# A change to a kernel

A Trainium2 kernel in raw Bass. Each change is traced through the code before it is run; then its result is given, and at the end why.

## The inputs

From the reference program:

~~~python
D_MODEL = 1024
BATCH = 1
SEQ = 256
DEPTH = 2
DEC_BATCH = 8
DEC_SEQ = 8
PAST_LEN = 2048
PAGE_SIZE = 128
N_EVEN = (DEPTH + 1) // 2
N_ODD = DEPTH // 2
RET_HEADS = 4
RET_DK = D_MODEL // 8
RET_DV = D_MODEL // 8
ML_HEADS = 4
ML_DK = D_MODEL // 8
ML_DV = D_MODEL // 8
ML_CONV = 4
HG_HEADS = 8
HG_DK = D_MODEL // 8
HG_DV = D_MODEL // 8
D_FF = 2816
N_EXPERTS = 8
TOP_K = 2
D_FF_EXPERT = 2816
RET_CHUNK = 128
ML_CHUNK = 128
HG_CHUNK = 16
ROPE_BASE = 10000.0
EPS = 1e-6
FORGET_BIAS_LO = 3.0
FORGET_BIAS_HI = 6.0
RET_W = RET_HEADS * RET_DV
ML_W = ML_HEADS * ML_DV
HG_W = HG_HEADS * HG_DV
AB_SPLITS = (RET_HEADS * RET_DK, RET_HEADS * RET_DK, RET_W, RET_W,
             ML_HEADS * ML_DK, ML_HEADS * ML_DK, ML_W, ML_W, ML_HEADS, ML_HEADS)
AB_IN = sum(AB_SPLITS)
C_SPLITS = (HG_HEADS * HG_DK, HG_HEADS * HG_DK, HG_W, HG_W)
C_IN = sum(C_SPLITS)
kernel_name = 'hybrid_retnet_mlstm_hgrn2_moe_step'
~~~

The reference program's inputs, by name, type and shape:

~~~text
x_prompt: float32 [1, 256, 1024]
x_sample: float32 [8, 8, 1024]
state_ret: float32 [1, 8, 4, 128, 128]
state_mlstm_c: float32 [1, 8, 4, 128, 128]
state_mlstm_n: float32 [1, 8, 4, 128]
state_mlstm_m: float32 [1, 8, 4]
state_conv: float32 [1, 8, 3, 1024]
state_hgrn: float32 [1, 8, 8, 128, 128]
ln_mix: float32 [2, 1024]
ln_ffn: float32 [2, 1024]
ln_final: float32 [1024]
w_in_ab: float32 [1, 1024, 4104]
b_gates_ab: float32 [1, 8]
conv_w_ab: float32 [1, 4, 1024]
conv_b_ab: float32 [1, 1024]
ret_gn: float32 [1, 512]
ml_gn: float32 [1, 512]
w_out_ab: float32 [1, 1024, 1024]
w_in_c: float32 [1, 1024, 4096]
hg_lower: float32 [2, 1024]
hg_gn: float32 [1, 1024]
w_out_c: float32 [1, 1024, 1024]
w_ffn_gate: float32 [1, 1024, 2816]
w_ffn_up: float32 [1, 1024, 2816]
w_ffn_down: float32 [1, 2816, 1024]
w_router: float32 [1, 1024, 8]
b_router: float32 [1, 8]
w_moe_gate: float32 [1, 8, 1024, 2816]
w_moe_up: float32 [1, 8, 1024, 2816]
w_moe_down: float32 [1, 8, 2816, 1024]
~~~

## The kernel

This version passes the check below. Parts that the changes do not touch are left out, as marked.

~~~python
import math
from contextlib import ExitStack
import numpy as np
import concourse.bass as bass
from concourse import mybir
F32 = mybir.dt.float32
I32 = mybir.dt.int32
F32R = mybir.dt.float32r
ALU = mybir.AluOpType
ACT = mybir.ActivationFunctionType
AX = mybir.AxisListType
P = 128
D = 1024
KD = D // P
# ... lines 15 to 19 left out
H4 = 4
HG = 8
DH = 128
# ... lines 23 to 35 left out
DSPLIT = 2
NST = 3
CH = 1024
CHW = [1024, 1024, 768]
NCH = 3
NUNIT = 35
SLOT_OF = [int(s) for s in "01230123012301230123012301230120312"]
STAGE_OF = [int(s) for s in "01234560123456012345601234560123456"]
NSPLIT = 4
NSTAGE = 7
CAP = 128
NBLOCK = 3 * NE
NZERO = 12
BIG = 1024.0
GAMMA = [1.0 - 2.0 ** (-5.0 - h) for h in range(H4)]
GROUP = {"rq": 0, "rk": 1, "rv": 2, "rg": 3, "mq": 4, "mk": 5, "mv": 6, "mo": 7}
AB_STEPS = [(w.rstrip("0123456789"), int("0" + w.lstrip("abcdefghijklmnopqrstuvwxyz_"))) for w in """
    rq gates rk rope0 rope1 columns rv score0 score1 mq0 mq1 along weigh0 mq2 along weigh1 conv0 center0 conv1
    silu0 mq3 along state0 wh wl wh state1 conv2 wl score2 conv3 silu1 mk0 mk1 silu2 wh silu3 score3 weigh2 mk2
    along weigh3 silu4 wl state2 conv4 mv0 conv5 mk3 along state3 conv6 wh silu5 shift4 wh mv1 wl silu6 mv2 mv3
# ... lines 56 to 62 stand in the diff
    f0 wh wl wh ms f1 forget0 f2 wh f3 ln0 wl forget1 forget2 forget3 q0 q1 wh wl scan0 q2 q3 f4 xa0 da1 f5 xa1
    pa0 wh wl la0 da2 la1 pa1 xa2 wl da3 pa2 xa3 rt f6 la2 f7 wh pa3 da4 da5 xa4 la3 la4 xa5 pa4 forget4 wl da6
    q4 forget5 sig1 pa5 forget6 la5 q5 xa6 la6 wh pa6 forget7 ln1 da7 scan1 xa7 q6 q7 wl la7 pa7 silu1 end0
    xend0 kend0 v0 xb0 v1 pb0 wh db1 wh xb1 wl lb0 turn0 lb1 v2 la8 v3 db2 pb1 v4 wl wh xb2 wl out0 v5 v6 pb2
# ... lines 67 to 74 stand in the diff
for _name, _width in (("ident", P), ("ones", P), ("inv_d", P), ("eps", 1), ("pick", 16), ("center", P),
                      ("cos", NT), ("sin", NT), ("decay", H4 * 320), ("qdec", H4 * SMP), ("kdec", 3 * H4),
                      ("mmask", 192), ("reset", NT), ("minrow", NT), ("level", 7 * P),
                      ("bmask", NB), ("hmask", NB // 2), ("rowbase", 3 * NE), ("tri", P), ("tie", 64), ("slot", CAP)):
    CONST[_name] = (_at, _width)
    _at += _width
NCONST = _at
NFIRST = CONST["pick"][0]
PRM = {}
_at = 0
for _name, _rows in (("ln_mix", 16), ("ln_ffn", 16), ("conv_w", 32), ("conv_b", 8),
                     ("ret_gn", 4), ("ml_gn", 4), ("hg_lower", 16), ("hg_gn", 8)):
    PRM[_name] = _at
    _at += _rows
NPRM = _at
def constants():
    c = np.zeros((P, NCONST), np.float32)
    def put(name, value):
        a, w = CONST[name]
        value = np.asarray(value, np.float64).reshape(len(value), w)
# ... lines 95 to 109 left out
    scale = DH ** -0.5
# ... lines 111 to 116 left out
    for h, g in enumerate(GAMMA):
        decay[:, h, :TP] = np.where(t >= s, g ** np.maximum(t - s, 0), 0) * scale
        decay[:SMP, h, TP:] = np.where(same, g ** np.maximum(t8 - s8, 0), 0) * scale
        qdec[:, h, :] = (g ** (np.arange(SMP) % TS + 1.0))[None, :] * scale
# ... lines 121 to 149 left out
def trunk_kernel(nc, A, O):
    with ExitStack() as ctx:
# ... lines 152 to 154 left out
        def S(name):
            if name not in sems:
                sems[name] = ctx.enter_context(nc.semaphore(name))
            return sems[name]
# ... lines 159 to 164 left out
        AT_RING, AT_HT, AT_ARENA = 0, RING, RING + KD * NT
# ... lines 166 to 205 left out
        OR = region(17696, KD, NT)
# ... lines 207 to 209 left out
        HEADS = ((0, 1, 2, 3, 4, 5), (6, 7))
        SQH = {"hn0": [region(NT * u, NT) for u in range(KD)],
               "hn1": [region(5120 + NT * u, NT) for u in range(KD)]}
# ... lines 213 to 216 left out
        OH = region(0, KD, NT)
# ... lines 218 to 228 left out
        HH = parts("h_hi", AT_HT, KD, NT)
        HL_A, HL_C, HL_O = parts("h_lo_a", AT_ARENA + 22064, KD, NT), parts("h_lo_c", AT_ARENA + 15616, KD, NT), \
# ... lines 231 to 241 left out
        WH = [parts(f"w_hi_{i}", at, UNIT) for i, at in enumerate(SLOT_AT)]
        WL = [parts(f"w_lo_{i}", at + UNIT, UNIT) for i, at in enumerate(SLOT_AT)]
# ... lines 244 to 317 left out
        RTOK = sb("RTOK", [P, 3])
# ... lines 319 to 334 left out
        plan = [(kind, c, half) for kind, order in (("ab", AB_ORDER), ("oab", range(2)), ("ffn", range(NFC)),
# ... lines 336 to 341 left out
        def unit_view(n, buffers):
# ... lines 343 to 346 left out
            return w[:, 0:UNIT].rearrange("p (k n) -> p k n", n=512 if kind == "ab" and plan[n][1] in WIDE else 256)
# ... lines 348 to 360 left out
        def after_fill(eng, name):
            kind, n = ticket[name]
            eng.wait_ge(filled[kind], n + 1)
        def after_empty(eng, name):
            kind, n = ticket[name]
            eng.wait_ge(emptied[kind], n + 1)
# ... lines 367 to 378 left out
        def _(pe):
            mm = nc.tensor.matmul
            part = {"act": "act", "dve": "dve", "tile": "act"}
            def open_bank(kind, ahead=0):
                kind = part[kind]
# ... lines 384 to 389 left out
            def close_bank(kind, ins, name):
                kind = part[kind]
# ... lines 392 to 450 left out
            def group_tiles(src, c, ready):
                for half in range(2):
                    key = ("ab", c, half)
                    w = need_unit(*key)
                    for j in range(4):
# ... lines 456 to 462 left out
                        if half == 1:
                            close_bank("act", ins, ("ab", c, j))
# ... lines 465 to 467 left out
                    else:
                        used_unit(key, "act", ("ab", c, 3))
            def group_tokens(src, c, tag):
                for half in range(2):
                    key = ("ab", c, half)
# ... lines 473 to 500 left out
            def center(u):
# ... lines 502 to 506 left out
                ins = mm(b[:, 0:NT], C("center"), OR[:, u, :], start=True, stop=True)
                close_bank("act", ins, ("cen", u))
            def head_variances(tag, g):
                b = open_bank("act")
                for n, u in enumerate(HEADS[g]):
                    if tag == "hn0":
                        after_empty(pe, ("cen", u))
                    else:
                        pe.wait_ge(S("hn1_squares"), u + 1)
                    ins = mm(b[0:KD, 0:NT], C("pick")[:, KD - 1 - n:2 * KD - 1 - n], SQH[tag][u],
                             start=(n == 0), stop=(n == len(HEADS[g]) - 1))
                close_bank("act", ins, (tag, "var", g))
            def head_scale(tag, u):
                g = 0 if u in HEADS[0] else 1
                pe.wait_ge(S(tag + "_scales"), g + 1)
                b = open_bank("dve" if g == 0 else "act")
                ins = mm(b[:, 0:NT], spread_row(HEADS[g].index(u)), rows[:, g, :], start=True, stop=True)
                close_bank("dve" if g == 0 else "act", ins, (tag, "scale", u))
# ... lines 525 to 547 left out
            HA = (HH, HL_A)
# ... lines 549 to 586 left out
            def state_prompt(layer, u):
# ... lines 588 to 597 left out
                close_bank("act", ins, ("sp", layer, u))
# ... lines 599 to 645 left out
            def piece_along(piece):
                if open_tile:
                    tile, after = open_tile.pop()
                    woven(tile, piece)
                    after()
# ... lines 651 to 653 left out
            for n, (name, u) in enumerate(AB_STEPS):
# ... lines 655 to 658 left out
                elif name in ("mq", "mk", "mo", "rg"):
                    key = ("ab", GROUP[name], u // 2)
                    tile = tile_parts(need_unit(*key), u % 2 * P, HA, "act", ("ab", GROUP[name], u), KD)
                    def tile_done(key=key, name=("ab", GROUP[name], u)):
# ... lines 663 to 670 left out
                elif name == "mv":
                    key = ("ab", GROUP[name], u // 3)
# ... lines 673 to 685 left out
                    turn_keys(0, u)
                elif name == "weigh":
                    piece_along(outputs(0, u, PB[:, u % 2, :], lambda: after_empty(pe, ("sc", 0, u)), QE[:, u % 2, :]))
                elif name == "state":
                    along = bool(open_tile)
                    if not along:
                        state_prompt(0, u)
                    piece_along(state_samples(0, u))
                    if along:
                        state_prompt(0, u)
                elif name == "center":
                    center(u)
                elif name == "var":
                    head_variances("hn0", u)
                elif name == "mix":
                    head_scale("hn0", u)
                elif name == "conv_out":
                    conv_rows()
                elif name == "n_out":
                    pe.wait_ge(S("n_out"), 1)
# ... lines 706 to 712 stand in the diff
                b = [open_bank("dve", j) for j in range(2)]
                for k in range(KD):
                    if k == HEADS[1][0]:
                        for u in HEADS[1]:
                            head_scale(heads, u)
                    pe.wait_ge(S(out), k + 1)
                    for j in range(2):
                        ins = product3(b[j][:, 0:NT], [x[:, k, j * P:(j + 1) * P] for x in w], [x[:, k, :] for x in src],
                                       k == 0, k == KD - 1)
                        if k == KD - 1:
                            close_bank("dve", ins, (kind, j))
                used_unit((kind, 0, 0), "dve", (kind, 1))
                add = mean_squares(tag)
                for k in range(2, KD):
                    if k % 2 == 0:
                        w = need_unit(kind, k // 4, k % 4 // 2)
                    gemm_tile(w, k % 2 * P, src, "dve", (kind, k), KD)
                    add(k - 2)
                    if k % 2:
                        used_unit((kind, k // 4, k % 4 // 2), "dve", (kind, k))
                return add
            part.update(act="tail_act", dve="tail_dve")
            add = projection_out("oab", HA, "n1", "hn0")
# ... lines 736 to 763 left out
            HC = (HH, HL_C)
# ... lines 765 to 783 left out
            def level_scores(s, j):
                L = LV[s][j % 2]
                pe.wait_ge(S(f"level_mul{s}"), 8 - j)
                if j == 7:
# ... lines 788 to 790 left out
                    close_bank("dve", ins, ("lv", s, j))
                    return
                for h in range(0, 4, 2):
# ... lines 794 to 799 left out
                    close_bank("dve", ins, ("lv", s, j, h) if h == 0 or j < 3 else ("lv", s, j))
                if j < 3:
# ... lines 802 to 804 left out
                    close_bank("dve", ins, ("lv", s, j))
            part.update(tile="tail_dve")
            for n, (name, u) in enumerate(C_STEPS):
# ... lines 808 to 820 left out
                elif name == "varc":
                    head_variances("hn1", u)
                elif name == "mixc":
                    head_scale("hn1", u)
                elif name == "ms":
                    add(KD - 2)
                    add(KD - 1)
                elif name == "rt":
                    token_roots("n2")
                elif name == "v":
                    key = ("c", 4 + u // 6, u // 3 % 2)
                    token_block(need_unit(*key), HC, key, ("V", 1, u // 6), u % 3)
                elif name in ("la", "lb"):
                    if u == 0:
                        same_scores("ab".index(name[1]))
                    else:
                        level_scores("ab".index(name[1]), 8 - u)
                elif name == "turn":
                    pe.wait_ge(S("hgrn_kend"), u // 4 + 1)
                    turn_keys(1, u)
                elif name == "out":
                    after_empty(pe, (("V", 1, u // 4), u % 4 // 2, 2))
                    piece_along(outputs(1, u, PH[:, u, :], lambda: after_empty(pe, ("lv", u // 4, 0)), Q[:, u, TP:NT]))
                elif name == "state":
# ... lines 845 to 851 stand in the diff
            for k in range(KD):
                if k == 4:
                    add(KD - 2)
                    add(KD - 1)
                pe.wait_ge(S("n3_value"), k + 1)
                ins = mm(b[0:NE, 0:NT], wrt[:, k, :], U_R[:, k, :], start=(k == 0), stop=(k == KD - 1))
                if k < CREDIT:
                    ins.then_inc(S("unit_used"), 1)
            close_bank("dve", ins, "logit_rows")
            token_roots("n3")
            pe.wait_ge(S("logits_ready"), 1)
            b = open_bank("dve")
            for i, (t0, tn) in enumerate(BLK):
                ins = nc.tensor.transpose(b[0:tn, i * NE:(i + 1) * NE], LGT[:, t0:t0 + tn], ident[0:NE, 0:NE])
            close_bank("dve", ins, "logits")
            for i, (t0, tn) in enumerate(BLK):
                for g in range(2):
                    b = open_bank("act")
                    for k in range(4):
                        ins = nc.tensor.transpose(b[0:tn, k * P:(k + 1) * P], U_R[:, 4 * g + k, t0:t0 + tn], ident)
# ... lines 872 to 908 left out
            def expert_round(it, last):
                def gate_or_up(kind, c, q):
# ... lines 911 to 918 left out
                    wh, wl = [w[SLOT_OF[p]][:, 0:unit_size(p)].rearrange("p (k n) -> p k n", n=CHW[c]) for w in (WH, WL)]
                    for j in range(2):
                        k = 2 * q + j
                        for g, at in bank_columns(c):
                            out = banks[(0 if kind == "g" else 2) + g][:, 0:at.stop - at.start]
                            ins = product3(out, (XGH[:, k, :], XGL[:, k, :]), (wh[:, j, at], wl[:, j, at]),
# ... lines 925 to 932 left out
                def down(c, r):
# ... lines 934 to 939 left out
                    wh, wl = [w[SLOT_OF[p]][:, :].rearrange("p (j n) -> p j n", n=D) for w in (WH, WL)]
                    for j in range(2):
                        ff = slice(AT_AT[c] + (2 * r + j) * P, AT_AT[c] + (2 * r + j + 1) * P)
                        for g in range(2):
                            at = slice(g * 512, (g + 1) * 512)
                            ins = product3(banks[4 + g][:, :], (ATH[:, ff], ATL[:, ff]), (wh[:, j, at], wl[:, j, at]),
# ... lines 946 to 977 left out
        def _(sp):
            x_p = A["x_prompt"][0].rearrange("(i p) d -> p i d", p=P)
            x_s = A["x_sample"].rearrange("b t d -> (b t) d")
            sp.dma_start(XN[:, 0:2, :], x_p).then_inc(S("x_in"), 16)
            sp.dma_start(XN[0:SMP, 2, :], x_s).then_inc(S("x_in"), 16)
            def load_dense(n):
                if n >= DSTAGE:
                    sp.wait_ge(S("dense_split"), n - DSTAGE + 1)
# ... lines 986 to 988 left out
                if key == "ffn":
                    at = slice(c * FC + half * P, c * FC + half * P + P)
                    sp.dma_start(v[:, :, 0:P], w_fg[:, :, at]).then_inc(sem, 16)
                    sp.dma_start(v[:, :, P:2 * P], w_fu[:, :, at]).then_inc(sem, 16)
                elif key == "fd":
                    src = w_fd[:, half * (FT // 2):(half + 1) * (FT // 2), c * P:(c + 1) * P]
                    sp.dma_start(v[:, 0:5, :], src[:, 0:5, :]).then_inc(sem, 16)
                    sp.dma_start(v[:, 5:11, :], src[:, 5:11, :]).then_inc(sem, 16)
                elif key == "ab" and c in WIDE:
                    for k in range(4 * half, 4 * half + 4, 2):
                        src = w_ab[:, k:k + 2, c * 512:(c + 1) * 512]
                        sp.dma_start(v[:, k - 4 * half:k - 4 * half + 2, :], src).then_inc(sem, 16)
                else:
                    at = slice(c * 512 + half * 256, c * 512 + (half + 1) * 256)
                    src = {"ab": w_ab, "oab": w_oab, "c": w_c, "oc": w_oc}[key][:, :, at]
                    sp.dma_start(v[:, 0:4, :], src[:, 0:4, :]).then_inc(sem, 16)
                    sp.dma_start(v[:, 4:8, :], src[:, 4:8, :]).then_inc(sem, 16)
            for n in range(NDENSE):
                load_dense(n)
                piece = n - place[("ffn", 2, 0)]
                if 0 <= piece < NZERO:
                    sp.wait_ge(S("zero"), 1)
                    flat = XD[CAP:(NBLOCK + 1) * CAP, :].rearrange("(p b) (r d) -> p (b r) d", p=P, d=256)
                    size = 4 * NBLOCK // NZERO
                    sp.dma_start(flat[:, piece * size:(piece + 1) * size, :], ZERO[:, :].unsqueeze(1).to_broadcast(
# ... lines 1014 to 1017 left out
            def load_unit(e, p):
# ... lines 1019 to 1021 left out
                if kind == "d":
                    v = stage.rearrange("p (j n) -> p j n", n=D)
                    for j in range(2):
                        k = c * CH // P + 2 * q + j
                        src = wd[:, bass.ds(e, 1), k:k + 1, :].rearrange("p o k n -> p (o k) n")
                        sp.dma_start(v[:, j:j + 1, :], src).then_inc(sem, 16)
                else:
                    n = CHW[c]
                    v = stage[:, 0:2 * n].rearrange("p (k n) -> p k n", n=n)
                    for j in range(2):
# ... lines 1032 to 1034 left out
                        sp.dma_start(v[:, j:j + 1, :], src).then_inc(sem, 16)
            def load_expert(e, done):
                for p in range(NU):
                    before = p - distance(STAGE_OF, p)
                    if done is not None:
                        sp.wait_ge(S("unit_split"), done + (before + 1))
                    elif before >= 0:
                        sp.wait_ge(S("unit_split"), before + 1)
                    load_unit(e, p)
            for i in range(NST):
                sp.wait_ge(S(f"state_out_{i}"), 16 * len(range(i, KD, NST)) * 2)
            after_fill(sp, ("oc", KD - 1))
            load_expert(0, None)
            sp.wait_ge(S("rounds_known"), 1)
            rounds = sp.value_load(NIT[0:1, 0:1], min_val=NE, max_val=3 * NE)
            final = sp.value_load(NIT[0:1, 1:2], min_val=NE - 1, max_val=3 * NE - 1)
            sp.wait_ge(S("rows_sent"), 16 * 6)
            with sp.Fori(1, rounds) as it:
                e = it & (NE - 1)
                sp.compute_val(e)
                sp.wait_ge(S("xg_full"), it * 2)
                sp.dma_start(XS, XDN[:, bass.ds(it, 1), :].rearrange("p o d -> p (o d)")).then_inc(S("xs_in"), 16)
                load_expert(e, it * NU)
            sp.wait_ge(S("rows_written"), rounds * 16 + 16 * NZERO)
            sp.dma_start(FETCH[:, 0:2], XD[0:P, 0:2]).then_inc(S("second_written"), 16)
            sp.wait_ge(S("xg_full"), rounds * 2)
            sp.wait_ge(S("unit_split"), final * NU + turn_of[("d", 1, 3)])
            gain = A["ln_final"].rearrange("(o d) -> o d", o=1).to_broadcast([P, D])
            sp.dma_start(GAIN, gain).then_inc(S("gain_in"), 16)
            y_p = O["y_prompt"][0].rearrange("(i p) d -> p i d", p=P)
            y_s = O["y_sample"].rearrange("b t d -> (b t) d")
            for i in range(3):
                sp.wait_ge(S("y_rows"), i + 1)
                if i < 2:
                    sp.dma_start(y_p[:, i:i + 1, :], YN[:, i:i + 1, :]).then_inc(S("y_out"), 16)
                else:
                    sp.dma_start(y_s, YN[0:SMP, 2, :]).then_inc(S("y_out"), 16)
            sp.wait_ge(S("y_out"), 48)
        @block.scalar
        def _(act):
# ... lines 1075 to 1080 left out
            def take(name):
                after_fill(act, name)
# ... lines 1083 to 1100 left out
            def split_dense():
# ... lines 1102 to 1107 left out
                fn(unit_flat(n, DWH), unit_flat(n, DST), ACT.Copy).then_inc(S("dense_hi"), 1)
            def high_of(tag, src, k, hi):
                act.wait_ge(S(tag + "_value"), k + 1)
                fn(hi[:, k, :], src[:, k, :], ACT.Copy).then_inc(S(tag + "_hi"), 1)
            def high(tag, src):
                for k in range(KD):
                    high_of(tag, src, k, HH)
# ... lines 1115 to 1131 left out
            fn(RS[:, :], RS[:, :], ACT.Sqrt, scale=1.0 / D, bias=C("eps")).then_inc(S("token_roots"), 1)
            free(fn(prm[:, :], take("prm")[:, 0:NPRM], ACT.Copy))
            split_dense()
            high("n0", OR)
            b = take("carry")
            act.wait_ge(S("history_zero"), 1)
            fn(CARRY.rearrange("p k n -> p (k n)"), b[:, 0:192], ACT.Copy)
            free(fn(NS0, b[:, 192:224], ACT.Copy))
            split_dense()
            act.wait_ge(S("wgate_in"), 16)
            fn(WGH[:, :, :], wgate[:, :, :], ACT.Copy).then_inc(S("wgate_hi"), 1)
# ... lines 1143 to 1149 left out
            def conv_in(k):
# ... lines 1151 to 1155 left out
                fn(seqs[:, :, 0:3], CARRY[:, k, :].rearrange("p (b j) -> p b j", j=3), ACT.Copy)
                b = take(("ab", 4 + k // 4, k % 4))
                fn(row[:, 3:SX], b[:, 0:TP], ACT.Copy)
                free(fn(seqs[:, :, 3:3 + TS], b[:, TP:NT].rearrange("p (b t) -> p b t", t=TS), ACT.Copy))
            def gate_rows():
# ... lines 1161 to 1165 left out
                n = step(fn(L_R, T_R, ACT.Exp, scale=-1.0))
# ... lines 1167 to 1171 left out
            def columns():
                b = take("cols")
                for i, (t0, tn) in enumerate(BLK):
                    ins = fn(SRC[0:tn, i].rearrange("p r h -> p (r h)"), b[0:tn, 8 * i:8 * i + 8], ACT.Copy)
                free(ins)
            def conv_rows():
                for g in range(2):
                    free(fn(CO[:, g * 512:(g + 1) * 512], take(("conv_out", g))[0:27, :], ACT.Copy))
                after_empty(act, ("conv_out", 1))
                act.dma_start(O["conv_p"][0, 0], CO[0:3, :]).then_inc(S("stores"), 16)
                act.dma_start(O["conv_s"][0].rearrange("b j c -> (b j) c"), CO[3:27, :]).then_inc(S("stores"), 16)
            def keys(layer, u, scale):
                b = take(("kn", layer, u))
                for i, (t0, tn) in enumerate(BLK):
                    dst, src = KN[0:tn, u % 2, i, :], b[0:tn, i * P:(i + 1) * P]
                    ins = fn(dst, src, ACT.Copy) if scale is None else fn(dst, src, ACT.Copy, scale=scale(i, tn))
                free(ins)
            def prompt_state(layer, u):
                b = take(("sp", layer, u))
                if u + 8 * layer >= 2:
                    act.wait_ge(S(f"sp_stored_{u % 2}"), 16 * ((u + 8 * layer) // 2))
                ins = fn(SPO[:, u % 2, :], b[:, 0:DH], ACT.Copy)
                if layer == 0 and u >= H4:
                    ins = fn(NRAW[:, u - H4, :], b[:, DH:DH + 9], ACT.Copy)
                free(ins)
                out = O["hg_p"] if layer else O["ret_p"] if u < H4 else O["mc_p"]
                after_empty(act, ("sp", layer, u))
                act.dma_start(out[0, 0, u if layer else u % H4], SPO[:, u % 2, :]).then_inc(S(f"sp_stored_{u % 2}"), 16)
            kdec = C("kdec").rearrange("p (i h) -> p i h", h=H4)
# ... lines 1201 to 1211 stand in the diff
                free(fn(SQH["hn0"][u], b[:, 0:NT], ACT.Square))
            def shift(u):
                b = take(("em", u))
                if u >= H4 + 2:
                    after_empty(act, ("den", u - 2))
                free(fn(EM[:, u % 2, :], b[:, 0:NT], ACT.Exp, scale=-1.0))
                after_empty(act, ("bc", u))
                h = u - H4
                fn(WB[:, 0:TP], WB[:, 0:TP], ACT.Exp, bias=SRC[:, 0, 0, h:h + 1])
                fn(WB[:, TP:384], WB[:, TP:384], ACT.Exp, bias=SRC[:, 1, 0, h:h + 1])
                fn(WB[0:SMP, 384:448], WB[0:SMP, 384:448], ACT.Exp,
                   bias=SRC[0:SMP, 2, 0, h:h + 1]).then_inc(S("w_exp"), 1)
            for name, u in AB_STEPS:
                if name in ("rq", "rk"):
                    split_dense()
                    for h in range(4):
                        if h == 3:
                            split_dense()
                        free(fn((Q, K)[GROUP[name]][:, h, :], take(("ab", GROUP[name], h))[:, 0:NT], ACT.Copy))
                elif name == "rv":
                    split_dense()
                    split_dense()
                elif name in ("mq", "mk", "mo", "rg"):
                    if name in ("mq", "mk"):
                        conv_in(4 * (GROUP[name] - 4) + u)
                    elif name == "mo":
                        free(fn(G[:, H4 + u, :], take(("ab", 7, u))[:, 0:NT], ACT.Sigmoid))
                    else:
                        free(fn(G[:, u, :], take(("ab", 3, u))[:, 0:NT], ACT.Silu))
                elif name == "wh":
                    split_dense()
                elif name == "gates":
                    gate_rows()
                elif name == "columns":
                    columns()
                elif name == "silu":
                    conv_silu(u)
                elif name == "shift":
                    shift(u)
                elif name == "score":
                    if u >= 2:
                        after_fill(act, ("ss", 0, u - 2, 1))
                    if u < H4:
                        keys(0, u, lambda i, tn: kdec[0:tn, i, u:u + 1])
                    else:
                        keys(0, u, lambda i, tn: SRC[0:tn, i, 1, u - H4:u - H4 + 1])
                elif name == "state":
                    prompt_state(0, u)
                elif name == "center":
# ... lines 1261 to 1266 stand in the diff
                    free(fn(NTO[:, :], take("n_out")[0:36, 0:P], ACT.Copy))
            after_empty(act, "n_out")
            act.dma_start(O["mn_s"][0].rearrange("b h k -> (b h) k"), NTO[0:32, :]).then_inc(S("stores"), 16)
            act.dma_start(O["mn_p"][0, 0], NTO[32:36, :]).then_inc(S("stores"), 16)
            act.dma_start(O["mm_s"][0].rearrange("b h -> h b"),
                          MT_R[:, TP:NT].rearrange("h (b t) -> h b t", t=TS)[:, :, TS - 1:TS].rearrange("h b o -> h (b o)"),
                          allow_slow_non_contiguous=True).then_inc(S("stores"), 16)
            act.dma_start(O["mm_p"][0].rearrange("b h -> h b"), MT_R[:, TP - 1:TP],
                          allow_slow_non_contiguous=True).then_inc(S("stores"), 16)
            def projected_out(kind, tag, src=None, hi=None):
                for u in range(4):
                    split_dense()
                    for k in (2 * u, 2 * u + 1):
                        squares(tag, lambda k: after_empty(act, (kind, k)), (k,))
                        if hi is not None:
                            high_of(tag, src, k, hi)
            after_fill(act, ("ab", 3, 3))
            mixed("hn0", "mix0", OR, lambda u: act.wait_ge(S("gated0"), u + 1) if u < H4 else
                  after_empty(act, ("hn0", "scale", u)))
# ... lines 1286 to 1289 left out
            for f in range(FT + 1):
                if f > 0:
                    after_empty(act, ("fu", f - 1))
                    fn(FTH[:, f - 1, :], SG[:, (f - 1) % NSG, :], ACT.Copy).then_inc(S("ff_hi"), 1)
# ... lines 1294 to 1297 left out
            for k in range(KD):
# ... lines 1299 to 1301 left out
                high_of("n2", U_C, k, HH)
# ... lines 1303 to 1308 left out
            for name, u in C_STEPS:
# ... lines 1310 to 1315 left out
                elif name == "rt":
                    b = take(("n2", "rt"))
                    fn(RTOK[:, 0:2], b[:, 0:2], ACT.Copy)
                    free(fn(RTOK[0:SMP, 2:3], b[0:SMP, 2:3], ACT.Copy))
                elif name == "wh":
# ... lines 1321 to 1329 left out
                    fn(Q[:, 4:8, :], Q[:, 4:8, :], ACT.Silu).then_inc(S("q_silu"), 1)
                elif name == "silug":
                    after_empty(act, ("c", "g", 4 * u + 3))
                    at = slice(4 * u, 4 * u + 4)
                    fn(GC[:, at, :], GC[:, at, :], ACT.Silu).then_inc(S("g_silu"), 1)
                elif name in ("xa", "xb"):
                    level_exps("ab".index(name[1]), 7 - u)
                elif name == "xend":
                    act.wait_ge(S("end_diff"), u + 1)
                    at = slice(4 * u, 4 * u + 4)
                    fn(LV[u][1][:, :, :], LV[u][1][:, :, :], ACT.Exp).then_inc(S("end_exp"), 1)
                    fn(ES[:, at, :], CUM[:, at, TP:NT], ACT.Exp).then_inc(S("end_exp"), 1)
                elif name == "turn":
                    if u >= 2:
                        after_fill(act, ("ss", 1, u - 2, 1))
                    keys(1, u, None)
                elif name == "out":
                    free(fn(OH[:, u, :], take(("num", 1, u))[:, 0:NT], ACT.Copy))
                elif name == "sq":
                    after_empty(act, ("num", 1, u))
# ... lines 1350 to 1355 stand in the diff
            mixed("hn1", "mix1", OH, lambda u: after_empty(act, ("hn1", "scale", u)))
            projected_out("oc", "n3")
            root("n3")
            b = take(("n3", "rt"))
            fn(RTOK[:, 0:2], b[:, 0:2], ACT.Copy)
            free(fn(RTOK[0:SMP, 2:3], b[0:SMP, 2:3], ACT.Copy))
            after_empty(act, ("n3", "rt"))
            for i, (t0, tn) in enumerate(BLK):
                for g in range(2):
                    free(fn(HN[0:tn, i, g * 512:(g + 1) * 512], take(("hn", i, g))[0:tn, :], ACT.Copy,
                            scale=RTOK[0:tn, i:i + 1]))
            act.wait_ge(S("router_diff"), 1)
            fn(GATE[:, :, :], GATE[:, :, :], ACT.Exp).then_inc(S("router_exp"), 1)
            def split_high(done, p, k):
                s = STAGE_OF[p]
                act.wait_ge(stage_landed[s], k * (32 * stage_uses[s]) + 32 * (STAGE_OF[:p].count(s) + 1))
                act.wait_ge(S("unit_used"), done + (p - distance(SLOT_OF, p) + 1 + CREDIT))
                fn(WH[SLOT_OF[p]][:, 0:unit_size(p)], STAGE[:, s, 0:unit_size(p)], ACT.Copy).then_inc(S("unit_hi"), 1)
            def tokens_high(k, g, first):
                act.wait_ge(S("xg_full"), k + g + 1)
                hi = XGH[:, 4 * g:4 * g + 4, :].rearrange("p k n -> p (k n)")
                fn(hi, banks[first + g][:, :], ACT.Copy).then_inc(S("xg_high"), 1)
# ... lines 1378 to 1387 left out
            def expert_round(it, last):
# ... lines 1389 to 1397 left out
                def turned(c):
                    act.wait_ge(S("t_full"), it * NCH + c + 1)
                    for g, at in bank_columns(c):
                        ins = fn(ATH[:, AT_AT[c] + at.start:AT_AT[c] + at.stop], banks[6 + g][:, 0:at.stop - at.start], ACT.Copy)
                    ins.then_inc(S("at_hi"), 1)
                for p in range(NU):
# ... lines 1404 to 1410 left out
                    if p == NU - 1 and last:
# ... lines 1412 to 1414 left out
                        fn(YS[:, 0:512], banks[4][:, :], ACT.Copy).then_inc(S("last_rows"), 1)
                    elif p == NU - 1:
                        act.wait_ge(S("unit_used"), it * NU + CREDIT + NU)
                        act.wait_ge(S("rows_written"), it * 16 + 16 * (NZERO + 1))
                        for g in range(2):
                            ins = fn(YS[:, g * 512:(g + 1) * 512], banks[4 + g][:, :], ACT.Copy)
# ... lines 1421 to 1434 left out
            for i, (t0, tn) in enumerate(BLK):
# ... lines 1436 to 1438 left out
                fn(SS[0:tn, i:i + 1], SS[0:tn, i:i + 1], ACT.Sqrt, scale=1.0 / D, bias=C("eps", tn)).then_inc(
# ... lines 1440 to 1444 left out
        def _(dve):
# ... lines 1446 to 1452 left out
            def take(name):
                after_fill(dve, name)
                kind, n = ticket[name]
                assert kind in ("dve", "tail_dve") or "scale" in name
# ... lines 1457 to 1475 left out
            def low(tag, k, src, lo, hi=HH):
                dve.wait_ge(S(tag + "_hi"), k + 1)
                v.tensor_tensor(lo[:, k, :], src[:, k, :], hi[:, k, :].bitcast(F32), ALU.subtract).then_inc(
                    S(tag + "_h"), 1)
# ... lines 1480 to 1499 left out
            scale = take("n0_scale")
            for k in range(KD + 1):
                if k < KD:
                    ins = v.scalar_tensor_tensor(out=OR[:, k, :], in0=xT[:, k, :], scalar=prow("ln_mix", k),
                                                 in1=scale[:, 0:NT], op0=ALU.mult, op1=ALU.mult)
# ... lines 1505 to 1507 left out
                if k > 0:
                    low("n0", k - 1, OR, HL_A)
# ... lines 1510 to 1536 left out
            def conv(k):
                cw = lambda j: prow("conv_w", j * KD + k)
                after_empty(dve, ("ab", 4 + k // 4, k % 4))
# ... lines 1540 to 1549 left out
            def rope(r):
                X4 = (Q, K)[r][:, 0:H4, :]
                after_empty(dve, ("ab", r, 3))
# ... lines 1553 to 1561 left out
            def new_states(layer, u, scale):
                slot = ST[:, u % NST]
                dve.wait_ge(S(f"state_in_{layer}_{u % NST}"), 16 * (u // NST + 1))
                for g in range(2):
                    b = take(("ss", layer, u, g))
                    for s in range(4):
                        q = 4 * g + s
                        ins = v.scalar_tensor_tensor(out=slot[:, q, :], in0=slot[:, q, :], scalar=scale(q),
# ... lines 1570 to 1606 left out
            def weighed(u):
                b = take(("num", 0, u))
                free(v.tensor_copy(OR[:, u, :], b[:, 0:NT]))
# ... lines 1610 to 1615 left out
            def finish(u):
                after_empty(dve, ("den", u))
                step(v.reciprocal(rsq[:, :], rsq[:, :]))
                step(v.tensor_tensor(OR[:, u, :], OR[:, u, :], rsq[:, :], ALU.mult))
                after_empty(dve, ("ab", 7, u - H4))
                v.tensor_tensor(OR[:, u, :], OR[:, u, :], G[:, u, :], ALU.mult).then_inc(S("o_mlstm"), 1)
            def head_reciprocals(tag, g):
                after_empty(dve, (tag, "var", g))
                v.reciprocal(HS[:, g, :], HS[:, g, :]).then_inc(S(tag + "_scales"), 1)
            def scaled_head(src, tag, u):
                b = take((tag, "scale", u))
                if tag == "hn0" and u >= H4:
                    free(v.scalar_tensor_tensor(out=src[:, u, :], in0=b[:, 0:NT], scalar=prow("ml_gn", u - H4),
                                                in1=src[:, u, :], op0=ALU.mult, op1=ALU.mult))
                else:
                    free(v.tensor_tensor(src[:, u, :], src[:, u, :], b[:, 0:NT], ALU.mult))
            def mlstm_state(u):
                new_states(0, u, lambda q: MDEC[:, u % 2, q:q + 1])
                after_empty(dve, ("sp", 0, u))
# ... lines 1635 to 1638 left out
                if u == KD - 1:
                    ins.then_inc(S("n_out"), 1)
            for name, u in AB_STEPS:
# ... lines 1642 to 1654 left out
                elif name == "wl":
# ... lines 1656 to 1663 left out
                    rope(u)
                elif name == "conv":
                    conv(u)
                elif name == "shift":
                    shift(u)
                elif name == "score":
                    if u >= 2:
                        after_fill(dve, ("num" if u < H4 + 2 else "den", *((0,) if u < H4 + 2 else ()), u - 2))
                    if u < H4:
                        ret_score(u)
                    else:
                        mlstm_score(u)
                elif name == "weigh":
                    weighed(u)
                elif name == "finish":
                    finish(u)
                elif name == "state":
                    if u < H4:
                        new_states(0, u, lambda q: GAMMA[u] ** TS)
                    else:
# ... lines 1684 to 1689 stand in the diff
                elif name == "gate":
                    after_empty(dve, ("hn0", "scale", u))
                    after_empty(dve, ("ab", 3, u))
# ... lines 1693 to 1707 stand in the diff
                    add_to_x((kind, k), k)
                    after_empty(dve, (kind, k))
                    gained(tag, row, k, dst)
                    if k > 0 and lo is not None:
                        low(tag, k - 1, dst, lo, hi)
                    if k % 2:
                        split_dense()
                if lo is not None:
                    low(tag, KD - 1, dst, lo, hi)
                scale_of(tag)
            bound = prm[:, PRM["hg_lower"]:PRM["hg_lower"] + 16].rearrange("p (a b) -> p a b", b=8)
            step(v.tensor_tensor(LBT[:, 2, :], bound[:, 0, :], bound[:, 1, :], ALU.max))
            v.tensor_tensor(LBT[:, 0, :], bound[:, 0, :], LBT[:, 2, :], ALU.subtract)
            v.tensor_tensor(LBT[:, 1, :], bound[:, 1, :], LBT[:, 2, :], ALU.subtract).then_inc(S("lb_max"), 1)
            mix(OR, "hn0", "mix0", HL_A)
            dve.wait_ge(S("lb_exp"), 1)
            step(v.tensor_tensor(LBT[:, 2, :], LBT[:, 0, :], LBT[:, 1, :], ALU.add))
            step(v.reciprocal(LBT[:, 2, :], LBT[:, 2, :]))
            step(v.tensor_tensor(LB, LBT[:, 1, :], LBT[:, 2, :], ALU.mult))
            step(v.tensor_scalar(OMLB, LB, -1.0, 1.0, ALU.mult, ALU.add))
# ... lines 1728 to 1746 left out
            for k in range(KD):
# ... lines 1748 to 1754 left out
                if k > 0:
                    low("n2", k - 1, U_C, HL_C)
                split_dense()
            low("n2", KD - 1, U_C, HL_C)
# ... lines 1759 to 1779 left out
            def level_scores(s, j):
                if j == 7:
                    b = take(("lv", s, j))
                    free(v.tensor_copy(PH[:, 4 * s:4 * s + 4, P:TP], b[:, :].rearrange("p (h n) -> p h n", n=P)))
                    return
                after_empty(dve, ("lv", s, j + 1) if j < 6 else ("diag", s, "s"))
                mask = level[:, j, :].bitcast(mybir.dt.uint32).unsqueeze(1).to_broadcast([P, 2, P])
                for h in range(0, 4, 2):
                    b = take(("lv", s, j, h) if h == 0 or j < 3 else ("lv", s, j))
# ... lines 1789 to 1792 left out
                if j < 3:
                    b = take(("lv", s, j))
# ... lines 1795 to 1809 left out
            for name, u in C_STEPS:
                if name in C_GROUP:
                    b = take(("c", name, u))
                    if name == "g" and u < 4:
                        after_fill(dve, ("lv", 0, 0))
                    dst = {"f": K, "q": Q, "g": GC}[name]
                    free(v.tensor_tensor(dst[:, u, :], b[:, 0:NT], rsq[:, :], ALU.mult))
                elif name == "wl":
# ... lines 1818 to 1834 left out
                elif name in ("pa", "pb"):
                    s = "ab".index(name[1])
                    dve.wait_ge(S("q_silu"), 4 + s)
                    level_products(s, 7 - u)
                elif name in ("da", "db"):
                    s = "ab".index(name[1])
                    if u > 1:
                        after_fill(dve, ("lv", s, 9 - u))
                    level_differences(s, 7 - u)
                elif name in ("la", "lb"):
                    s = "ab".index(name[1])
                    if u == 0:
                        same_scores(s)
                    else:
                        level_scores(s, 8 - u)
                elif name == "end":
                    at = slice(4 * u, 4 * u + 4)
                    end = LV[u][1]
                    after_fill(dve, ("lv", u, 1))
                    v.tensor_tensor(end[:, :, 0:TP], CUM[:, at, TP - 1:TP].to_broadcast([P, 4, TP]), CUM[:, at, 0:TP],
                                    ALU.subtract)
                    cs = CUM[:, at, TP:NT].rearrange("p h (b t) -> p h b t", t=TS)
                    v.tensor_tensor(end[:, :, TP:NT].rearrange("p h (b t) -> p h b t", t=TS),
                                    cs[:, :, :, TS - 1:TS].to_broadcast([P, 4, NB, TS]), cs,
                                    ALU.subtract).then_inc(S("end_diff"), 1)
                elif name == "kend":
                    at = slice(4 * u, 4 * u + 4)
                    dve.wait_ge(S("end_exp"), 2 * u + 2)
                    v.tensor_tensor(K[:, at, :], K[:, at, :], LV[u][1][:, :, :], ALU.mult).then_inc(S("hgrn_kend"), 1)
                    v.tensor_tensor(Q[:, at, TP:NT], Q[:, at, TP:NT], ES[:, at, :], ALU.mult).then_inc(S("qe1"), 1)
                elif name == "state":
                    dec = ES[:, u, :].rearrange("p (b t) -> p b t", t=TS)[:, :, TS - 1]
# ... lines 1867 to 1872 stand in the diff
                elif name == "gate":
                    dve.wait_ge(S("hn1_squares"), u + 1)
                    dve.wait_ge(S("g_silu"), u // 4 + 1)
                    v.scalar_tensor_tensor(out=OH[:, u, :], in0=OH[:, u, :], scalar=prow("hg_gn", u), in1=GC[:, u, :],
                                           op0=ALU.mult, op1=ALU.mult).then_inc(S("gated1"), 1)
            after_fill(dve, ("lv", 1, 0))
            mix(OH, "hn1", "mix1", HL_O)
            v.memset(HN[SMP:P, 2, :], 0.0)
            v.memset(ONE[SMP:P, 2, :], 0.0)
            projected_out("oc", "n3", 8, U_R)
            b = take("logit_rows")
            dve.wait_ge(S("router_in"), 32)
            free(v.tensor_tensor(LGT, b[0:NE, 0:NT], rsq[0:NE, :], ALU.mult))
            after_empty(dve, "logit_rows")
            v.tensor_scalar(LGT, LGT, brt[:, 0:1], None, ALU.add).then_inc(S("logits_ready"), 1)
            step(v.memset(LG[:, :, :], 0.0))
            b = take("logits")
            v.tensor_copy(LG[:, 0:2, :], b[:, 0:16].rearrange("p (i e) -> p i e", e=NE))
            free(v.tensor_copy(LG[0:SMP, 2, :], b[0:SMP, 16:24]))
            after_empty(dve, "logits")
# ... lines 1893 to 2039 left out
        def _(pool):
# ... lines 2041 to 2058 left out
            def spread(layer, u):
                if u >= 1:
                    after_fill(pool, ("ss", layer, u - 1, 1))
# ... lines 2062 to 2075 left out
            def conv_tail(k):
                after_empty(pool, ("ab", 4 + k // 4, k % 4))
# ... lines 2078 to 2100 left out
            after_fill(pool, ("fd", KD - 1))
# ... lines 2102 to 2154 left out
~~~

## The check

Each version is built for the chip and then run in the instruction-level simulator with its race detector on. The run must end, and the outputs must be finite and agree with the reference within bounds. A version can fail by a data race, a semaphore race, a deadlock, NaN or inf, wrong values, a read of memory that it has not written, or a refusal by the build. The simulator fills memory that was never written with NaN and refuses most reads of bytes that still belong to an earlier tile. The race detector takes semaphore waits and drains, with what follows from them, as order. Queue order serves between TensorE's matmuls and transposes, except in the row-tile case below; on another engine it does not order a compute instruction's write after an earlier compute instruction's read, whatever the distance. It also counts as data races, when nothing orders them, two engines on one PSUM bank and 32-partition quadrant, reads included; two matmuls from different row tiles of one tiling mode into one bank and quadrant; and two Pool instructions in which different Q7 cores both read or both write the same 16 partitions, the cores being counted from each operand's start partition. A wait on an engine's compute instruction covers its earlier compute instructions. Most reads of SBUF or PSUM bytes last written under another tensor's name are refused, padding included.

## Change 1, to the kernel above

~~~diff
--- before.py
+++ after.py
@@ -56,7 +56,8 @@
     conv7 center1 silu7 wl mv4 score4 mv5 mo0 weigh4 wh shift5 mo1 along state4 wl score5 wh center2 wl mo2
     finish4 weigh5 finish5 center3 center4 conv_out rg0 along state5 center5 var0 root0 shift6 score6 mo3 weigh6
     mix0 mix1 wh mix2 gate0 wl wh wl rg1 shift7 finish6 score7 mix3 gate1 rg2 along state6 rg3 along weigh7
-    center6 finish7 state7 center7 mix4 wh gate2 gate3 n_out mix5 wl
+    center6 finish7 state7 center7 mix4 wh mix5 part0 part1 var1 gate2 gate3 root1 part2 part3 n_out part4 part5
+    wl
 """.split()]
 C_GROUP = {"f": 2, "q": 0, "g": 6}
 C_STEPS = [(w.rstrip("0123456789"), int("0" + w.lstrip("abcdefghijklmnopqrstuvwxyz_"))) for w in """
@@ -67,8 +68,8 @@
     lb2 db3 state0 turn1 v7 xb3 lb3 sq0 v8 wh pb3 out1 wl v9 turn2 db4 out2 sq1 db5 xb4 lb4 state1 v10 state2
     pb4 db6 xb5 g0 lb5 turn3 sq2 xb6 wh v11 pb5 out3 wh wl pb6 sq3 lb6 wl g1 db7 xb7 g2 pb7 g3 lb7 end1 state3
     xend1 wh g4 lb8 kend1 g5 wh wl turn4 turn5 silug0 out4 wl sq4 gate0 out5 sq5 varc0 rootc0 state4 g6 gate1
-    gate2 mixc0 g7 gate3 state5 turn6 turn7 out6 mixc1 mixc2 mixc3 out7 state6 wl sq6 gate4 gate5 mixc4 sq7
-    gate6 mixc5 wh silug1 gate7 state7
+    gate2 mixc0 g7 gate3 state5 silug1 turn6 turn7 out6 mixc1 mixc2 mixc3 sq6 out7 state6 part0 part1 wl gate4
+    gate5 mixc4 sq7 mixc5 part2 part3 varc1 gate6 gate7 rootc1 wh part4 part5 state7
 """.split()]
 CONST = {}
 _at = 0
@@ -706,7 +707,6 @@
                     b = open_bank("act")
                     ins = nc.tensor.transpose(b[0:36, 0:P], NOUT, ident)
                     close_bank("act", ins, "n_out")
-            head_variances("hn0", 1)
             def projection_out(kind, src, tag, heads):
                 out = {"oab": "mix0_h", "oc": "mix1_h"}[kind]
                 w = need_unit(kind, 0, 0)
@@ -845,7 +845,6 @@
                     after_empty(pe, (("V", 1, u // 4), u % 4 // 2, 2))
                     state_prompt(1, u)
                     piece_along(state_samples(1, u))
-            head_variances("hn1", 1)
             add = projection_out("oc", (HH, HL_O), "n3", "hn1")
             pe.wait_ge(S("router_in"), 32)
             b = open_bank("dve")
@@ -1201,11 +1200,11 @@
             def head_roots(tag, g):
                 free(fn(HS[:, g, :], take((tag, "var", g))[0:KD, 0:NT], ACT.Sqrt, bias=C("eps", KD)))
             def mixed(tag, out, src, after):
-                for u in range(KD):
-                    if u == 2:
-                        head_roots(tag, 1)
-                    after(u)
-                    fn(HH[:, u, :], src[:, u, :], ACT.Copy).then_inc(S(out + "_hi"), 1)
+                for u in HEADS[1]:
+                    part_high(out, u, src, after)
+            def part_high(out, u, src, after):
+                after(u)
+                fn(HH[:, u, :], src[:, u, :], ACT.Copy).then_inc(S(out + "_hi"), 1)
             def centered(u):
                 b = take(("cen", u))
                 fn(OR[:, u, :], b[:, 0:NT], ACT.Copy)
@@ -1261,6 +1260,10 @@
                     centered(u)
                 elif name == "root":
                     head_roots("hn0", u)
+                elif name == "part":
+                    after_fill(act, ("ab", 3, 3))
+                    part_high("mix0", u, OR, lambda u: act.wait_ge(S("gated0"), u + 1) if u < H4 else
+                              after_empty(act, ("hn0", "scale", u)))
                 elif name == "conv_out":
                     conv_rows()
                 elif name == "n_out":
@@ -1350,6 +1353,9 @@
                     fn(SQH["hn1"][u], OH[:, u, :], ACT.Square).then_inc(S("hn1_squares"), 1)
                 elif name == "rootc":
                     head_roots("hn1", u)
+                elif name == "part":
+                    after_fill(act, ("c", "g", 7))
+                    part_high("mix1", u, OH, lambda u: after_empty(act, ("hn1", "scale", u)))
                 elif name == "state":
                     prompt_state(1, u)
             after_fill(act, ("c", "g", 7))
@@ -1684,6 +1690,8 @@
                         mlstm_state(u)
                 elif name == "root":
                     head_reciprocals("hn0", u)
+                elif name == "part":
+                    low("mix0", u, OR, HL_A)
                 elif name == "mix":
                     after_empty(dve, ("cen", u))
                     scaled_head(OR, "hn0", u)
@@ -1693,15 +1701,12 @@
                     v.scalar_tensor_tensor(out=OR[:, u, :], in0=OR[:, u, :], scalar=prow("ret_gn", u), in1=G[:, u, :],
                                            op0=ALU.mult, op1=ALU.mult).then_inc(S("gated0"), 1)
             def mix(src, tag, out, lo):
-                for u in range(KD):
-                    if u == 2:
-                        head_reciprocals(tag, 1)
-                    if u in HEADS[1]:
-                        if tag == "hn1":
-                            dve.wait_ge(S("gated1"), u + 1)
-                        else:
-                            after_empty(dve, ("cen", u))
-                        scaled_head(src, tag, u)
+                for u in HEADS[1]:
+                    if tag == "hn1":
+                        dve.wait_ge(S("gated1"), u + 1)
+                    else:
+                        after_empty(dve, ("cen", u))
+                    scaled_head(src, tag, u)
                     low(out, u, src, lo)
             def projected_out(kind, tag, row, dst, lo=None, hi=None):
                 for k in range(KD):
@@ -1867,6 +1872,9 @@
                     new_states(1, u, lambda q: dec[:, q:q + 1])
                 elif name == "rootc":
                     head_reciprocals("hn1", u)
+                elif name == "part":
+                    after_fill(dve, ("lv", 1, 0))
+                    low("mix1", u, OH, HL_O)
                 elif name == "mixc":
                     dve.wait_ge(S("gated1"), u + 1)
                     scaled_head(OH, "hn1", u)
~~~

### Trace

1. The hunks, in order.
- `AB_STEPS` tail: `mix5` moves ahead of `gate2`; `part0..5`, `var1` and `root1` are added; `n_out` now stands after `part3`.
- `C_STEPS` tail: `silug1` and `sq6` move earlier; `wh` moves after `rootc1`; `part0..5`, `varc1` and `rootc1` are added; `gate6 gate7` follow `varc1`.
- TensorE: both post-loop calls `head_variances(...,1)` go ("act" banks).
- ScalarE: `mixed` covers only `HEADS[1]`, without roots; new `part_high` writes `HH[:, u, :]` and increments `mix0_hi` or `mix1_hi`; new `part` branches in both loops.
- VectorE: `part` branches call `low`, writing `HL_A` or `HL_O`; `mix` covers only heads 6 and 7, without reciprocals.

2. Does each removed call have exactly one replacement? `var1` reaches `head_variances("hn0", u)`, and `varc1` reaches the "hn1" form. `root1` and `rootc1` reach `head_roots(…,1)` on ScalarE and `head_reciprocals(…,1)` on VectorE. So `hn0_scales` and `hn1_scales` still rise to 2, once per layer. The word "part1" parses to ("part", 1). VectorE compares names with tuples such as `("pa", "pb")`, so "part" does not match them.

3. Counts of `mix0_hi`: `part0..5` give 1..6, then `mixed` gives 7 and 8 for u = 6, 7. `low` waits `k + 1`, in the same order 0..7 on VectorE. `mix0_h` is incremented once per `low`, and TensorE waits `k + 1` in `projection_out`. First trip 1, middle trip u = 4 at 5, last at 8. The mix1 counts are the same.

4. Bank order. "act" in layer 0: TensorE issues center7, var1, n_out; ScalarE takes center7, root1, n_out. They agree. In layer 1 TensorE issues num 7, state6, varc1, state7; ScalarE takes out7, state6, rootc1, state7. "dve" order: mix4, mix5 on both engines, and mixc4, mixc5 on both. The moved variance keeps its bank kind: its old place preceded the first `part.update(act="tail_act", …)`, and its second old place followed it, as now.

5. Can the layer-0 tail deadlock? ScalarE `part0` and `part1` need `gated0` 1 and 2, from gate0 and gate1, far earlier. VectorE `part0` and `part1` then pass. TensorE `var1` needs `("cen", 6)` and `("cen", 7)` emptied, which ScalarE did at center6 and center7. ScalarE `root1` takes it. VectorE runs gate2, gate3, then `root1`, waiting only for ScalarE's `root1`. ScalarE `part2`/`part3` need `gated0` 3 and 4, already issued before VectorE's `root1`. `n_out` needs state7 on VectorE, already passed. `part4`/`part5` need scales 4 and 5 emptied at mix4 and mix5. No cycle. Heads 6 and 7 are scaled by TensorE at k = 6, after `mix0_h` reaches 6, which the parts supply.

6. Are `HH` and `HL_A` still being read by TensorE in layer 0? They are the `HA` operands until the last rg tile. rg3 is woven by the `along` before weigh7, and `part` has `after_fill(act, ("ab", 3, 3))`. VectorE's `low` writes `HL_A` only after `mix0_hi`, so it inherits that order. `HL_A` stays under its own name. `OR[:, u, :]` is final: for u < 4 after the gate, for 4 and 5 after the scale. This closes.

7. `HS[:, 1, :]` and the row 0 that TensorE reads for mix5 lie in different free columns. In layer 1, `rootc1` overwrites it after `take` of varc1, a TensorE instruction later than the hn0 scale matmuls, which closes the write after read.

8. Layer 1, early `silug1`: `after_empty(act, ("c", "g", 7))` waits for VectorE's g7. VectorE reaches g7 after mixc0, which needs its own gate0, rootc0 and TensorE's mixc0. The g7 tile on TensorE precedes the ScalarE wait and needs nothing after it on ScalarE. `gate4` still waits `g_silu` 2. Early `sq6` waits `("num", 1, 6)`, its own producer; sq4 likewise precedes out5. Squares count: sq6 gives 7, sq7 gives 8.

9. Layer-1 waits: `part0` on ScalarE follows state6 and needs scale 0 emptied, done at mixc0; `part1` needs mixc1. VectorE `part0` follows its state6 and mixc3. TensorE mixc4, mixc5, varc1 need two free "dve" banks, one free "act" bank and `hn1_squares` 7, 8. Could VectorE's `wl` wait for the late `wh`? Counting printed C words gives 16 `wh` and 16 `wl`, the last `wl` ahead of the last `wh`. If they pair, VectorE sits at `wl` while ScalarE needs parts 0..3 (scales 0..3, all emptied), sq7 and varc1. TensorE then needs two "dve" banks without VectorE; `projection_out` already opens two at once. So `rootc1` and `wh` proceed. No cycle. Then gate6, gate7 and `rootc1` on VectorE pass; part4 and part5 need mixc4 and mixc5, both before. state7 comes last on all.

10. Early `HH` writes in layer 1: `after_fill(act, ("c", "g", 7))` is the last `HC` reader, and v11 comes before it. `OH[:, u, :]` is gated and scaled before each part: gate4, gate5 precede mixc4, mixc5.

11. Early `HL_O` writes, before state7. Its offset is in left-out lines. The branch waits `after_fill(dve, ("lv", 1, 0))`, and `low` waits `mix1_hi`, whose ScalarE producer follows out7's `take`. Thus every level matmul, out6 and out7, turn7 and kend1 (through `hgrn_kend` and the turn) are ordered before the write. What remains unfinished includes state7: its key, value and `ES` reads. Whether `HL_O` shares bytes with those cannot be read off; the printed guard names only the levels. No fault is shown.

12. Operands: `part_high` is an SBUF copy, `low` the existing subtract; no new shape or memory. The variance matmuls keep their bank kinds. For VectorE write-after-read, `low` writes bytes whose earlier reads are covered through ScalarE's semaphore.

13. Weighing: counts, bank orders and waits close. The riskiest access is `low("mix1", u, OH, HL_O)` before state7, closed as far as printed by `after_fill(dve, ("lv", 1, 0))` and the `mix1_hi` wait. The forecast is a pass, with the hidden placement of `HL_O` as the residual risk.

Verdict before the run: it passes the check (chance of passing: 77 in 100).

### Result

The version failed with a semaphore race.

~~~text
SemaphoreRace: DVE (I-10215) increments semaphore 115:emptied_by_tail_act from 31 to 32 and is not ordered after Activation (I-8163)'s wait for it >= 31, which can be met by Activation (I-8161) (incremented it to 31) and also by this update: on hardware the wait may pass after either.
~~~

## Trying a fix

The message: the VectorE increment of `emptied_by_tail_act` from 31 to 32 is unordered after the ScalarE wait for 31, which ScalarE's own increment I-8161 should meet. That pair is likely `free(ins)` and `after_empty(act, ("sp", layer, u))` in `prompt_state(1, 7)`; `scaled_head(OH, "hn1", 6)` then frees the next "act" bank from VectorE. Formerly the second variance followed state7, so `root` and `hn1_scales` ordered that bank after ScalarE's wait. The new tail of `C_STEPS` puts `varc1`, `rootc1`, `part4` and `part5` before `state7`, so TensorE's `head_scale` owes nothing to it on ScalarE. A repair must put the wait before a step that TensorE awaits; moving `state7` before `part4` does so. Layer 0 is safe: `n_out` counts "act", its scales 6 and 7 "tail_act".

~~~diff
--- before.py
+++ after.py
@@ -70,5 +70,5 @@
     xend1 wh g4 lb8 kend1 g5 wh wl turn4 turn5 silug0 out4 wl sq4 gate0 out5 sq5 varc0 rootc0 state4 g6 gate1
     gate2 mixc0 g7 gate3 state5 silug1 turn6 turn7 out6 mixc1 mixc2 mixc3 sq6 out7 state6 part0 part1 wl gate4
-    gate5 mixc4 sq7 mixc5 part2 part3 varc1 gate6 gate7 rootc1 wh part4 part5 state7
+    gate5 mixc4 sq7 mixc5 part2 part3 varc1 gate6 gate7 rootc1 wh state7 part4 part5
 """.split()]
 CONST = {}
~~~

ScalarE's wait now precedes `part5`, whose `mix1_hi` lets VectorE raise `mix1_h` to 6; TensorE waits for that before `head_scale` 6, so the increment to 32 follows the wait. TensorE still issues varc1 before state7, and ScalarE and VectorE take them in that order, so bank order and counts stand. State7 needs no part, hence no cycle. The residual risk is the hidden `HL_O` placement, which parts 0 to 3 still write early. Chance of passing: 84 in 100.

The patched version passed the check.

The run confirms the order: with `state7` ahead of `part4`, the race is gone and no second fault shows. The definitions of `free` and of the bank tickets are left out, so the pairing with `prompt_state(1, 7)` and `scaled_head(OH, "hn1", 6)` is read from the message and the printed calls; the passing run bears it out. The patched version was not run on a chip. It cures the fault and gives up only the lead of parts 4 and 5 over `state7`. "A repair must put the wait before a step that TensorE awaits" is too strong: VectorE waiting for the counted increment would also do. `part4 state7 part5` would likely serve too.

## Why change 1 failed

A counting wait must not be satisfiable by another engine's unordered increment in place of one that it counts. `open_bank("dve" if g == 0 else "act")` with `free(...)` in `scaled_head` gives one count two releasing engines. Before the change, `mixed` ran `head_roots(tag, 1)` after ScalarE's last state, which held VectorE's releases back.

On a chip the early pass could send `SPO` before its copy completes: the Trainium skill's PSUM page says the sequencer waits only for dispatch. That harm was not run.

The trace in hindsight. Step 4 stopped short. Its order "ScalarE takes out7, state6, rootc1, state7" is true, but it ended there: the next act-kind banks are hn1 scales 6 and 7, released by VectorE. It did not ask which engine releases each bank, though `emptied[kind]` in `after_empty` shows one count for the kind.

Step 2 checked that each moved root and variance still ran once, but never asked which waits the old position of `head_roots(tag, 1)` had ordered. Step 9's "state7 comes last on all" was the cue. The patched version changes just that: `state7` now precedes `part4` and `part5`. In layer 0, `root1` still follows state7.

Step 13's "counts, bank orders and waits close" is therefore false, and it ranked the `HL_O` write as riskiest instead; the patched version passes with parts 0 to 3 still writing there before state7. The word count in step 9, 16 `wh` and 16 `wl`, is right.

To carry over. When a step that links two engines is moved or removed, list every counted semaphore that more than one engine increments, and check for each wait on that count that every increment it does not count is ordered after the wait or after the increments it counts.
